# A change to a kernel

A Trainium2 kernel in raw Bass. Each change is traced through the code before it is run; then its result is given, and at the end why.

## The inputs

From the reference program:

~~~python
D_MODEL = 1024
BATCH = 1
SEQ = 256
DEPTH = 2
MEM_LEN = 256
GRID_W = 64
CHUNK = 128
Q_BLOCK = 128
EPS = 1e-6
GM_GROUPS = 4
GM_GROUP_DIM = 128
GM_WIDTH = GM_GROUPS * GM_GROUP_DIM
HEAD_DIM = 64
N_Q_HEADS = 8
N_KV_HEADS = 2
Q_PER_KV = N_Q_HEADS // N_KV_HEADS
ATT_WIDTH = N_Q_HEADS * HEAD_DIM
KV_WIDTH = N_KV_HEADS * HEAD_DIM
ROPE_THETA = 10000.0
MIX_WIDTH = GM_WIDTH + ATT_WIDTH
IN_WIDTH = 2 * GM_WIDTH + ATT_WIDTH + 2 * KV_WIDTH
SPLITS = (GM_WIDTH, 2 * GM_WIDTH, 2 * GM_WIDTH + ATT_WIDTH, 2 * GM_WIDTH + ATT_WIDTH + KV_WIDTH)
X_HEADS = 4
X_HEAD_DIM = D_MODEL // X_HEADS
N_EXPERTS = 16
EC_FACTOR = 2
EXPERT_FF = 1024
RWKV_HEADS = 8
RWKV_HEAD_DIM = 64
RWKV_DIM = RWKV_HEADS * RWKV_HEAD_DIM
DECAY_LORA = 64
ICLR_LORA = 64
GATE_LORA = 128
LNX_EPS = 64e-5
MLA_HEADS = 8
QK_NOPE_DIM = 64
QK_ROPE_DIM = 32
V_HEAD_DIM = 64
Q_LORA_RANK = 256
KV_LORA_RANK = 128
NEG_INF = -1e30
FFN_DIM = 2816
CONV_WIDTH = 3
NORM_EPS = 1e-6
MAX_POS_OFFSET = 1024
def setup_inputs(seed=0):
    out = dict(first_inputs(seed))
    for name, value in second_inputs(seed + 1).items():
        if name != "x":
            out[name + "_2"] = value
    return out
def setup_inputs(seed=0):
    import zlib
    import numpy as np
    out = dict(_drawn_inputs(seed))
    spreads = {}
    factors = {'xattn_norm_g': 4.088,
     'attn_norm_2': 2.767,
     'iclr_base_2': 2.971,
     'lnx_w_2': 6.483,
     'lnx_b_2': 6.608,
     'q_norm_2': 8.0,
     'kv_norm_2': 7.12,
     'conv_b_2': 3.676,
     'final_norm_2': 7.883,
     'ffn_norm_2': 2.969}
    for name, (base, spread) in spreads.items():
        noise = np.random.default_rng([zlib.crc32(name.encode()), seed]).standard_normal(out[name].shape)
        drawn = base * np.exp(spread * noise) if base else spread * noise
        out[name] = jnp.asarray(drawn.astype(out[name].dtype))
    for name, factor in factors.items():
        out[name] = (out[name] * factor).astype(out[name].dtype)
    return out
~~~

## The kernel

This version passes the check below. Parts that the changes do not touch are left out, as marked.

~~~python
import math
import numpy as np
import concourse.bass as bass
from concourse import mybir
from concourse.alu_op_type import AluOpType as ALU
F32 = mybir.dt.float32
F32R = mybir.dt.float32r
I32 = mybir.dt.int32
ACT = mybir.ActivationFunctionType
AX = mybir.AxisListType
P = 128
D = 1024
KD = D // P
T = 256
NT = T // P
L = 2
EPS = 1e-6
BANK = 512
GM_W, GM_G = 512, 4
NQ, NKV, HD = 8, 2, 64
HEADS_QK = NQ + NKV
XH, XD = 4, 256
# ... lines 23 to 35 left out
NF = FFN // P
# ... lines 37 to 77 left out
    at = 0
# ... lines 79 to 90 left out
        at, width = CONST_COLS[name]
# ... lines 92 to 126 left out
    cols, at = {}, 0
# ... lines 128 to 174 left out
def group(name, pre=(), first=(), mid=(), second=(), post=(), later=None):
    layers = [first] * (L - 1) + [first if later is None else later]
    GROUPS[name] = (pre, *layers, mid, *[second] * L, post)
group("mem", pre=[("mem_loaded", 16 * NT)], first=[("memory_weights_loaded", 64)], later=[], mid=[("down_rows_loaded", 16)])
group("ident", pre=[("ident_loaded", 16)])
group("lead2", second=[("w_in2_lead", 16)])
group("tables", pre=[("tables_loaded", 48)])
group("x0", pre=[("x0_loaded", 16)])
group("x1", pre=[("x1_loaded", 16)])
group("lead", first=[("w_in_lead", 16)])
group("lead_rows", pre=[("w_in1_lead_rows", 16)], mid=[("w_in_lead_rows", 16), ("w_in2_lead_rows", 16)])
group("lead_hi", pre=[("lead1_hi", 3)], mid=[("lead_hi", 1), ("lead2_hi", 1)])
group("lead_lo", pre=[("lead1_lo", 3)], mid=[("lead_lo", 1), ("lead2_lo", 1)])
group("last_down", first=[("last_down_half", 16)])
for n, c in (("m_sq", 2), ("m_rstd", 1), ("m_mean", 1), ("m_T", 4), ("m_cols_a", 4)):
    group(n, pre=[(n, c)])
group("soon", pre=[("soon0_loaded", 16)], first=[("soon1_loaded", 16)], second=[("soon2_loaded", 16)])
group("soon_set", first=[("par1_set", 1)], second=[("par2_set", 1)])
group("late", first=[("late1_loaded", 16)], second=[("late2_loaded", 16)])
group("first_gate", first=[("first_gate_loaded", 16 * GATE_SLOTS), ("third_gate_loaded", 16 * (GATE_SLOTS + 1))])
group("first_rows", first=[("x_summed", 1), ("first_rows_used", 1)])
group("up_rows", first=[("third_up_rows_loaded", 16)])
group("second_up", first=[("second_up_loaded", 16)], later=[("second_up_loaded", 32)])
# ... lines 198 to 207 stand in the diff
             ("h3_rstd", 1)],
      mid=[("f1_rstd", 1)], second=[("n1_rstd", 1), ("l_rstd", 1), ("n2_rstd", 1)],
      post=[("f2_rstd", 2)])
group("norm_mean",
      first=[("h1_mean", 1), ("k_mean", 1), ("q_mean", 1), ("v_mean", 1), ("br_mean", 1), ("h2_mean", 1), ("h3_mean", 2)],
# ... lines 213 to 219 stand in the diff
group("factors_act", second=[("n1_spread", 1), ("n2_spread", 1)])
group("factors_dve", second=[("n1_diag", 1), ("n2_diag", 1)])
group("gain_set", mid=[("gain_set", 1), ("bscale", 1)])
group("rw_in", second=[("rw_in", SHIFT_TILES // 2)])
group("up_in", second=[("up_in", NUP)])
group("norm_T", first=[("h1_T", 4), ("br_T", 4), ("h2_T", 4), ("h3_T", 4)],
      later=[("h1_T", 4), ("bg_T", 2), ("ba_T", 2), ("h2_T", 4), ("h3_T", 4)],
      second=[("n1_T", 4), ("l_T", 2), ("n2_T", 4)])
group("norm_cols_a", first=[("h1_cols_a", KD), ("br_cols_a", KD), ("h2_cols_a", KD), ("h3_cols_a", 4)],
      later=[("h1_cols_a", KD), ("bg_cols_a", 4), ("ba_cols_a", 4), ("h2_cols_a", KD), ("h3_cols_a", 4)],
      second=[("n1_cols_a", KD), ("l_cols", 3), ("n2_cols_a", KD)])
group("norm_cols_d", first=[("h1_cols_d", KD), ("br_cols_d", KD), ("h2_cols_d", KD), ("h3_cols_d", 4)],
      later=[("h1_cols_d", KD), ("bg_cols_d", 4), ("ba_cols_d", 4), ("h2_cols_d", KD), ("h3_cols_d", 4)],
      second=[("n1_cols_d", KD), ("n1_whole", 1), ("n2_cols_d", KD)])
group("mix_pe", first=[("qkv_full", 4), ("gm_u_full", 2), ("qk_T", 3), ("gm_v_full", 2), ("mix_full", 2)],
      later=[("qkv_full", 4), ("gm_v_full", 2), ("qk_T", 3), ("mix_full", 2), ("gm_u_full", 2)])
group("mix_act", first=[("q_squares", 2), ("k_squares", 2), ("u_gelu", 2), ("q_cols", 2), ("v_gelu", 2)],
      later=[("q_squares", 2), ("k_squares", 2), ("v_gelu", 2), ("q_cols", 2), ("u_gelu", 2)])
group("mix_dve", first=[("q_rows", 2), ("k_rows", 2), ("k_ss", 1), ("q_rot", 1), ("q_ss", 1), ("k_rot", 1), ("k_cols", 1),
                        ("gm_rows", 2 * GM_G)],
      later=[("q_rows", 2), ("k_rows", 2), ("k_ss", 1), ("q_rot", 1), ("q_ss", 1), ("k_rot", 1), ("k_cols", 1), ("gm_sum", 2),
             ("u_raw", 2), ("gm_rows", 2)])
group("gqa_pe_scores", first=[("sc_full", 2)], second=[("s2_full", 4)])
group("gqa_pe_turn", first=[("pT_full", 8)], second=[("p2_T", 6)])
group("gqa_pe_out", first=[("at_full", 2)], second=[("o2_full", 2)])
group("gqa_act_exp", first=[("sc_exp", 2 * NQ)], second=[("s2_exp", 2 * MH)])
group("gqa_act_cols", first=[("pT_a", 4)], second=[("p2_cols_a", 3)])
# ... lines 247 to 255 stand in the diff
group("mem_pe", first=[("xq_full", 4), ("xs_full", 2), ("xpT_full", 4), ("xo_full", 4)],
      later=[("xq_full", 3), ("xsa_full", 2), ("xq3_full", 1), ("xpTa_full", 2), ("xsb_full", 2), ("xoa_full", 2), ("xpTb_full", 2),
             ("xob_full", 2)])
group("mem_act", first=[("xq_cols", 4), ("xs_exp", NT * XH), ("xpT_a", 2), ("xo_cols_a", 4)],
      later=[("xq_cols", 3), ("xsa_exp", 4), ("xq3_cols", 1), ("xpTa_a", 1), ("xsb0_exp", 2), ("xoa0_hi", 1), ("xsb1_exp", 2),
             ("xoa1_hi", 1), ("xpTb_a", 1), ("xob_hi", 2)])
group("memk_pe", first=[("xk_full", 4), ("xv0_full", 2), ("xv1_full", 1), ("xv2_full", 1)])
group("memk_act", first=[("xk_cols", 3), ("xv0_rows", 2), ("xv1_rows", 1), ("xv2_rows", 1)],
      later=[("xk_cols", 4), ("xv0_rows", 2), ("xv1_rows", 1), ("xv2_rows", 1)])
group("memk_dve", first=[("xk0_cols", 1)], later=[])
group("mem_scale", first=[("xs_scale", 1)])
group("mem_dve", first=[("xs_max", 2), ("xp_rows", 2), ("xpT_d", 2), ("xo_cols_d", 4)],
      later=[("xsa_max", 2), ("xpa_rows", 2), ("xpTa_d", 1), ("xsb_max", 2), ("xoa_lo", 2), ("xpb_rows", 2), ("xpTb_d", 1),
             ("xob_lo", 2)])
group("route_pe", first=[("router_parts", 1), ("router_full", 1), ("aff_T", 1), ("top_T", 1)])
group("route_act", first=[("router_exp", 2)])
group("x_perm", first=[("x_perm", 4)])
group("route_dve", first=[("router_rows", 1), ("router_max", 1), ("aff_rows", 1), ("top_found", 1), ("topc_set", 1)])
group("acc_full", first=[("acc_full", 2)])
for n in ("onehot", "gated", "tok_full", "tok_rows", "tokens_T", "pick_T", "gu_full", "gu_T", "tok_cols", "hid_cols", "pick", "gate_silu",
          "dn_rows_a", "dn_rows_d"):
    group(n, first=[(n, E)])
group("dn_full", first=[("dn_full", 2 * E)])
group("gu_rows", first=[("gu_rows", E + 1)])
group("start_dve", pre=[("warm_set", 1), ("m_rows", 2), ("m_cols_d", 4), ("rope_ang", 1)])
group("rope_act", mid=[("rope_set", 2)])
for n, c in (("rw_full", 7), ("kk_full", 2), ("lat_full", 2), ("lora_full", 4), ("kk_root", 2), ("kk_sq", 1), ("kk_unit", 1), ("lat_rows", 2)):
    group(n, second=[(n, c)])
# ... lines 284 to 290 left out
    group(n, second=[(n, c)])
# ... lines 292 to 330 left out
    def at(self, signal, l, k=None):
        sem, layers = self.of[signal]
        _, start, n = layers[l]
        k = n if k is None else k
        assert 0 <= k <= n, signal
        return sem, start + k
# ... lines 337 to 345 left out
def allocate(nc, ctx):
# ... lines 347 to 353 left out
    m.xn = sb("xn", NT, D)
    hT_at = -(-nc.sbuf_base // 32) * 32
    m.hT = sb("hT", KD, T)
# ... lines 357 to 362 left out
    m.stat = sb("stat", 256)
# ... lines 364 to 368 left out
    m.extra = sb("extra", SLAB)
# ... lines 370 to 373 left out
    m.at, m.prev = m.s.at, m.s.prev
    def const(name):
        at, width = CONST_COLS[name]
# ... lines 377 to 380 left out
        at, width = cols[name]
# ... lines 382 to 408 left out
    xk, xv = m.extra[:, 0:KD * T], m.extra[:, KD * T:KD * T + NT * D]
# ... lines 410 to 418 left out
    extra_rows = m.extra[:, :].rearrange("p (c n) -> p c n", n=D)
# ... lines 420 to 422 left out
    m.second_up_rows = (m.hT[:, :, :].rearrange("p k n -> p (k n)").rearrange("p (c n) -> p c n", n=D), m.x[:, :, :])
# ... lines 424 to 440 left out
    flat = m.xn[:, :, :].rearrange("p t d -> p (t d)")
# ... lines 442 to 451 left out
    m.S = view(NCH - 2, PAIRS, HD, at=9536)
# ... lines 453 to 461 left out
    m.kmT = m.xn[:, :, :].rearrange("p t (h b) -> p (t h) b", b=T)
    m.pm = (view(MH, P, at=after_lat + 2 * PAIRS * T), m.hT[:, :, :])
    m.pmT = m.xn[:, :, :].rearrange("p t (h k b) -> p (t h) k b", k=2, b=P)
# ... lines 465 to 488 left out
    m.fin2 = m.hT[:, 0:4, :].rearrange("p k n -> p (k n)")
# ... lines 490 to 496 left out
def act_high_columns(m, act, dst, gain, full, base, done, banks=range(4), bank=0, k0=0):
    for b in banks:
        act.wait_ge(full, base + b + 1)
        for k in (2 * b, 2 * b + 1):
            m.nc.scalar.activation(dst[:, k0 + k, :], m.ps[:, bank + b, (k % 2) * T:(k % 2 + 1) * T], ACT.Copy,
                                   scale=gain[:, k0 + k:k0 + k + 1]).then_inc(done, 1)
# ... lines 503 to 514 left out
def act_squares(m, act, src, junk, sums, scale, done):
    for s, j, c in zip(src, junk, sums):
        m.nc.scalar.activation(j, s, ACT.Square, scale=scale, accum_out=c).then_inc(done, 1)
# ... lines 518 to 529 left out
def act_columns(m, act, dst, gain, full, base, done, bank):
    for b in (0, 1):
        act.wait_ge(full, base + b + 1)
        for k in (2 * b, 2 * b + 1):
            m.nc.scalar.activation(dst[:, k, :], m.ps[:, bank + b, (k % 2) * T:(k % 2 + 1) * T], ACT.Copy,
                                   scale=gain[:, k:k + 1]).then_inc(done, 1)
# ... lines 536 to 570 left out
def scalar_memory_squares(m, act):
    act.wait_ge(*m.at("mem_loaded", 0))
    act.wait_ge(*m.at("h1_sq", 0))
    act_squares(m, act, [m.mem_rows[:, t, :] for t in range(NT)], [m.xn[:, t, :] for t in range(NT)],
# ... lines 575 to 578 left out
def gpsimd_rstd(m, pool, l, name, squares, c, width, eps):
    at = CONST_COLS["eps"][0] + eps
    out = m.stat[:, 64 + c:64 + c + width]
    pool.wait_ge(*m.at(squares, l))
    m.nc.gpsimd.tensor_tensor(out, m.stat[:, c:c + width], m.con[:, at:at + width], ALU.add).then_inc(m.s(name + "_mean"), 1)
    pool.wait_ge(*m.at(name + "_mean", l))
    m.nc.gpsimd.tensor_tensor(out, out, m.const("neg_half").to_broadcast([P, width]), ALU.pow).then_inc(m.s(name + "_rstd"), 1)
def gpsimd_rstd_halves(m, pool, l, name, squares):
    eps = CONST_COLS["eps"][0]
    first, second, sums, out = m.stat[:, 0:2], m.stat[:, 2:4], m.stat[:, 66:68], m.stat[:, 64:66]
    pool.wait_ge(*m.at(squares, l, 2))
    m.nc.gpsimd.tensor_tensor(sums, first, m.con[:, eps:eps + NT], ALU.add).then_inc(m.s(name + "_mean"), 1)
    pool.wait_ge(*m.at(squares, l, 4))
    pool.wait_ge(*m.at(name + "_mean", l, 1))
    m.nc.gpsimd.tensor_tensor(sums, sums, second, ALU.add).then_inc(m.s(name + "_mean"), 1)
# ... lines 594 to 607 left out
def x_ready(m, eng, l, half):
# ... lines 609 to 611 left out
    else:
        eng.wait_ge(*m.at("x_routed_a", l - 1, half + 1))
# ... lines 614 to 616 left out
def sync_first(m, sp, l):
# ... lines 618 to 650 left out
    if l == 0:
        sp.dma_start(m.extra[:, :].rearrange("p (c n) -> p c n", n=D), expert("w_up", 1, 0)).then_inc(m.s("second_up_loaded"), 16)
# ... lines 653 to 665 left out
    def into_slots(first, names, e, held, parts=2, skipped=0):
# ... lines 667 to 740 left out
    for nh, loaded in ((0, m.s("last_down_half")), (1, m.landed[LAST_SLOT])):
# ... lines 742 to 749 left out
        first, i = g.w_in, IN_SLAB[q]
    elif q < g.h_xq:
        first, i = g.w_out, q - g.h_out
    elif q < g.h_xv:
        first, i = g.w_xq, (q - g.h_xq) // 2
    elif q < g.h_xo:
        first, i = g.w_xv, (q - g.h_xv) // 2
    else:
        first, i = g.w_xo, XO_ORDER[l][q - g.h_xo][0]
# ... lines 759 to 765 left out
    at = part * size
# ... lines 767 to 781 left out
def tensor_first(m, pe, l):
    nc, ps, at = m.nc, m.ps, m.at
# ... lines 784 to 793 left out
    def into_residual(first, q0, cols, half_cols, full, next_columns, second_bank_read=None):
# ... lines 795 to 947 left out
        nh, kh = OUT_ORDER[l][i]
# ... lines 949 to 964 left out
    if l:
# ... lines 966 to 983 left out
        pe_columns(m, m.xn, m.s("bg_T"), range(2), bank=6)
        attended(1)
        pe.wait_ge(*at("at_rows", l, 1))
        out_of_branches(0)
        pe.wait_ge(*at("ba_xn", l))
        pe_columns(m, m.xn, m.s("ba_T"), range(2), bank=2, k0=4)
# ... lines 990 to 1014 left out
    pe_columns(m, m.xn, m.s("br_T"))
# ... lines 1016 to 1090 left out
    nc, ps, at, s, g = m.nc, m.ps, m.at, m.s, DENSE[l]
# ... lines 1092 to 1135 left out
        nh, kh = XO_ORDER[l][i]
# ... lines 1137 to 1180 left out
def tensor_experts(m, pe, l, release, free_released, next_columns):
    nc, ps, at, s = m.nc, m.ps, m.at, m.s
# ... lines 1183 to 1190 left out
    for half in range(2):
# ... lines 1192 to 1196 left out
        for g in range(4):
            k = 4 * half + g
            ins = mm(ps[CAP * g:CAP * g + CAP, 4, 0:T], router[:, (k - g % 2) * E:(k - g % 2) * E + CAP], m.hT[:, k, :],
# ... lines 1200 to 1225 left out
    def gather(n, behind_up=True):
        pe.wait_ge(s("onehot"), n)
        for t in range(NT):
            for g in range(4):
                ins = mm(ps[CAP * g:CAP * g + CAP, 2, 0:T], m.onehot[:, t, :], m.xn[:, t, g * T:(g + 1) * T],
# ... lines 1231 to 1269 left out
    def expert(e, first=False, second=False, third=False, last=False):
# ... lines 1271 to 1302 left out
        if last:
            last_gate_up(n, w, slab_landed)
        for k in range(0 if last else KD):
# ... lines 1306 to 1321 left out
        if not last:
            gather(n + 1, behind_up=not second)
        pe.wait_ge(m.s("gu_rows"), n + l + (1 if last else 0))
        if l == 0 and FIRST_JOB <= e < FIRST_JOB + JOBS:
            pe.wait_ge(*memory_job_read(m, e - FIRST_JOB))
        if last:
# ... lines 1328 to 1333 left out
        for c in range(0 if last else 4):
            ins = nc.tensor.transpose(ps[:, 0, c * P:(c + 1) * P], m.gu[:, c::4], m.ident)
        ins.then_inc(m.s("gu_T"), 1)
        if not last:
# ... lines 1338 to 1340 left out
        if not last:
# ... lines 1342 to 1350 left out
        def combine(nh, used):
# ... lines 1352 to 1357 left out
            if last:
# ... lines 1359 to 1362 left out
        for nh in range(2):
            ins = down_rows(0, nh)
        ins.then_inc(m.free[4], 1)
        if last:
# ... lines 1367 to 1387 left out
    expert(0, first=True)
    expert(1, second=True)
# ... lines 1390 to 1415 left out
    expert(E - 1, last=True)
def norm_squares(m, act, x_ready, done, junk=None):
    sem, count = x_ready
    for t in range(NT):
        act.wait_ge(sem, count - (NT - 1 - t))
        act_squares(m, act, [m.x[:, t, :]], [(m.xn if junk is None else junk)[:, t, :]], [m.stat[:, t:t + 1]], D ** -0.5, done)
def two(bank):
    return bank.rearrange("p (a b) -> p a b", b=T)
S_MAX, S_SUM, S_INV = 128, 144, 160
S_XMAX, S_XSUM, S_XINV = 176, 184, 192
S_RMAX, S_RSUM, S_RINV = 200, 202, 204
S_XSCALE = 224
S_BOTH = 226
S_WARM = 228
def scalar_mix(m, act, l, split, gelu):
    nc, ps, at, s = m.nc, m.ps, m.at, m.s
# ... lines 1432 to 1444 left out
    act_squares(m, act, [m.vg[:, t, :] for t in range(NT)], [m.xn[:, t, 0:GM_W] for t in range(NT)],
                [col(4 + t) for t in range(NT)], GM_W ** -0.5, s("v_sq"))
    for t in range(NT):
# ... lines 1448 to 1450 left out
        for j in range(NQ):
            h = 4 * (j // 2 % 2) + 2 * (j % 2) + j // 4
            go(m.p[l][:, j, :], two(ps[:, score_bank(t) + j // 2, :])[:, j % 2, :], ACT.Exp, bias=col(S_MAX + NQ * t + j),
               scale=col(96 + NQ * t + h), accum_out=col(S_SUM + NQ * t + h)).then_inc(s("sc_exp"), 1)
# ... lines 1455 to 1460 left out
    def branch_squares(t, br):
        part = slice(br * GM_W, (br + 1) * GM_W)
        go(m.xn[:, t, part], m.merged[l][:, t, part], ACT.Square, scale=GM_W ** -0.5,
# ... lines 1464 to 1467 left out
    for t in range(NT):
        act.wait_ge(*at("at_rows", l, t + 1))
# ... lines 1470 to 1484 left out
def scalar_mix_later(m, act, l, split, gelu):
    nc, ps, at, s, g = m.nc, m.ps, m.at, m.s, DENSE[l]
    go = nc.scalar.activation
    col = lambda c: m.stat[:, c:c + 1]
    def exponentials(t, js):
        for j in js:
            h = 4 * (j // 2 % 2) + 2 * (j % 2) + j // 4
            go(m.p[l][:, j, :], two(ps[:, score_bank(t) + j // 2, :])[:, j % 2, :], ACT.Exp, bias=col(S_MAX + NQ * t + j),
               scale=col(96 + NQ * t + h), accum_out=col(S_SUM + NQ * t + h)).then_inc(s("sc_exp"), 1)
# ... lines 1494 to 1498 left out
    def branch_squares(t, br, done):
        part = slice(br * GM_W, (br + 1) * GM_W)
        go(m.xn[:, t, part], m.merged[l][:, t, part], ACT.Square, scale=GM_W ** -0.5,
# ... lines 1502 to 1505 left out
    act_squares(m, act, [m.vg[:, t, :] for t in range(NT)], [m.xn[:, t, 0:GM_W] for t in range(NT)],
# ... lines 1507 to 1516 left out
    for t in range(NT):
        act.wait_ge(*at("u_raw", l, t + 1))
        go(m.ug[:, t, :], m.ug[:, t, :], ACT.Gelu_apprx_tanh, scale=col(64 + t)).then_inc(s("u_gelu"), 1)
# ... lines 1520 to 1530 left out
    for t in range(NT):
        act.wait_ge(*at("at_rows", l, t + 1))
# ... lines 1533 to 1541 left out
def scalar_first(m, act, l):
    nc, ps, at, s = m.nc, m.ps, m.at, m.s
    go = nc.scalar.activation
    col = lambda c: m.stat[:, c:c + 1]
    def high_columns(dst, src, gain):
        return go(dst, src, ACT.Copy, scale=gain)
# ... lines 1548 to 1575 left out
    act_squares(m, act, [m.x[:, t, :] for t in range(NT)], [m.xn[:, t, :] for t in range(NT)], [col(t) for t in range(NT)],
                D ** -0.5, s("h1_sq"))
    def squares(q0, n, t, b, done):
        act.wait_ge(*at("q_rows" if n == BANK else "k_rows", l, t + 1))
        go(m.qk_sq[:, t, q0:q0 + n], ps[:, b + t, 0:n], ACT.Square, scale=col(64 + t)).then_inc(s(done), 1)
    def gelu(dst, full, b, done):
        for t in range(NT):
            act.wait_ge(*at(full, l, t + 1))
            go(dst[:, t, :], ps[:, b + t, :], ACT.Gelu_apprx_tanh, scale=col(64 + t)).then_inc(s(done), 1)
# ... lines 1585 to 1605 left out
    def expert_order(half):
        part = slice(half * BANK, (half + 1) * BANK)
        act.wait_ge(*at("h3_sq", l, 2 * half + 2))
        for t in range(NT):
            go(m.xn[:, t, part].rearrange("p (c i) -> p i c", c=4), m.x[:, t, part].rearrange("p (i c) -> p i c", c=4), ACT.Copy)\
# ... lines 1611 to 1613 left out
    for half in range(2):
# ... lines 1615 to 1618 left out
        act_squares(m, act, [m.x[:, t, part] for t in range(NT)], [m.xn[:, t, part] for t in range(NT)],
# ... lines 1620 to 1624 left out
    for t in range(NT):
        go(m.aff[:, t, :], ps[:, 5, t * E:(t + 1) * E], ACT.Exp, bias=col(S_RMAX + t), scale=col(64 + t), accum_out=col(S_RSUM + t))\
# ... lines 1627 to 1660 left out
def scalar_memory(m, act, l, split):
    nc, ps, at, s = m.nc, m.ps, m.at, m.s
# ... lines 1663 to 1680 left out
    for t in range(NT):
        act.wait_ge(*at("xs_max", l, t + 1))
        for h in range(XH):
            go(m.xp[:, t, h, :], two(ps[:, 4 + 2 * t + h // 2, :])[:, h % 2, :], ACT.Exp, bias=col(S_XMAX + XH * t + h),
               scale=col(S_XSCALE + t), accum_out=col(S_XSUM + XH * t + h)).then_inc(s("xs_exp"), 1)
# ... lines 1686 to 1697 left out
def scalar_memory_pairs(m, act, l, split):
    nc, ps, at, s, g = m.nc, m.ps, m.at, m.s, DENSE[l]
# ... lines 1700 to 1704 left out
    def exponentials(pair, t, ready, done):
        act.wait_ge(*at(ready, l, t + 1))
        for i in range(2):
            h = 2 * pair + i
            go(m.xp[:, t, h, :], two(ps[:, XS_BANKS[pair][t], :])[:, i, :], ACT.Exp, bias=col(S_XMAX + XH * t + h),
               scale=col(S_XSCALE + t), accum_out=col(S_XSUM + XH * t + h)).then_inc(s(done), 1)
# ... lines 1711 to 1737 left out
def scalar_routed(m, act, l, nh):
    act.wait_ge(*m.at("acc_full", l, nh + 1))
    m.nc.scalar.activation(m.x[:, 0, nh * BANK:(nh + 1) * BANK], m.ps[:, 4 + 2 * nh, :], ACT.Copy).then_inc(m.s("x_routed_a"), 1)
# ... lines 1741 to 1755 left out
def expert_columns(m, eng, l, done, b, scaled):
    eng.wait_ge(*m.at("h3_T", l, b + 1))
    for k in (2 * b, 2 * b + 1):
        scaled(m.hT[:, k, :], m.ps[:, b, (k % 2) * T:(k % 2 + 1) * T], m.par1("ffn_g")[:, k:k + 1]).then_inc(m.s(done), 1)
def gpsimd_first(m, pool, l):
    at, s = m.at, m.s
# ... lines 1762 to 1782 left out
def add_into_x(m, dve, full, base, done, halves=(0, 1)):
    for i in range(2 * halves[0], 2 * halves[-1] + 2):
        nh, t = i // 2, i % 2
        dve.wait_ge(full, base + i + 1)
        xs = m.x[:, t, nh * BANK:(nh + 1) * BANK]
        m.nc.vector.tensor_tensor(xs, xs, m.ps[:, 4 + i, :], ALU.add).then_inc(done, 1)
# ... lines 1789 to 1808 left out
def vector_mix(m, dve, l):
    v, ps, at, s = m.nc.vector, m.ps, m.at, m.s
# ... lines 1811 to 1841 left out
    def turn(t, h0, h1):
# ... lines 1843 to 1852 left out
        return v.tensor_tensor(y1, y1, t1, ALU.add)
# ... lines 1854 to 1865 left out
    for t in range(NT):
        dve.wait_ge(*at("qkv_full", l, 2 + t + 1))
        scale = m.stat[:, 64 + t:65 + t]
        v.scalar_tensor_tensor(by_heads(m.raw[:, t, BANK:BANK + NKV * HD]), by_heads(ps[:, 6 + t, 0:NKV * HD]), scale,
                               k_g.to_broadcast([P, NKV, HD]), ALU.mult, ALU.mult)
        v.tensor_scalar(m.raw[:, t, BANK + NKV * HD:], ps[:, 6 + t, NKV * HD:2 * NKV * HD], scale, None, ALU.mult)\
# ... lines 1872 to 1876 left out
    v.tensor_reduce(ss_k, sq[:, :, NQ:], axis=AX.X, op=ALU.add).then_inc(s("k_ss"), 1)
# ... lines 1878 to 1882 left out
    v.tensor_reduce(ss_q, sq[:, :, 0:NQ], axis=AX.X, op=ALU.add).then_inc(s("q_ss"), 1)
# ... lines 1884 to 1918 left out
    def attended(t):
# ... lines 1920 to 1924 left out
        v.tensor_tensor(m.merged[l][:, t, GM_W:].rearrange("p (h d) -> p h d", d=HD),
                        ps[:, score_bank(t), :].rearrange("p (h d) -> p h d", d=HD), bc(inv, HD), ALU.mult)\
            .then_inc(s("at_rows"), 1)
# ... lines 1928 to 1932 left out
    if l:
        value_norm()
        maxima(0)
        for t in range(NT):
            dve.wait_ge(*at("mix_full", l, t + 1))
            for g in range(GM_G):
                part = slice(g * P, (g + 1) * P)
                ins = v.tensor_scalar(m.merged[l][:, t, part], ps[:, t, part], m.par1("b_s")[:, g:g + 1], None, ALU.add)
# ... lines 1941 to 1954 left out
        def branch_rows(br, name):
            part = slice(br * GM_W, (br + 1) * GM_W)
            dve.wait_ge(*at(name + "_rstd", l))
            for t in range(NT):
                c = 70 + 2 * br + t
                v.tensor_scalar(m.xn[:, t, part], m.merged[l][:, t, part], m.stat[:, c:c + 1], None, ALU.mult)\
# ... lines 1961 to 1984 left out
    for t in range(NT):
        dve.wait_ge(*at("mix_full", l, t + 1))
        for g in range(GM_G):
            part = slice(g * P, (g + 1) * P)
            v.scalar_tensor_tensor(m.merged[l][:, t, part], ps[:, 5 + t, part], m.par1("b_s")[:, g:g + 1], m.ug[:, t, part],
                                   ALU.add, ALU.mult).then_inc(s("gm_rows"), 1)
# ... lines 1991 to 1993 left out
    for t in range(NT):
        for br in range(2):
            part = slice(br * GM_W, (br + 1) * GM_W)
            c = 70 + 2 * t + br
            v.tensor_scalar(m.xn[:, t, part], m.merged[l][:, t, part], m.stat[:, c:c + 1], None, ALU.mult).then_inc(s("br_xn"), 1)
# ... lines 1999 to 2007 left out
    v, ps, at, s = m.nc.vector, m.ps, m.at, m.s
# ... lines 2009 to 2025 left out
def vector_memory_scores(m, dve, l, split):
    v, ps, at, s = m.nc.vector, m.ps, m.at, m.s
# ... lines 2028 to 2055 left out
    v.tensor_tensor(m.memT, m.mem_hi[:, :, :], m.mem_lo[:, :, :], ALU.add).then_inc(s("mem_whole"), 1)
def vector_memory_pairs(m, dve, l, split):
    v, ps, at, s, g = m.nc.vector, m.ps, m.at, m.s, DENSE[l]
# ... lines 2059 to 2105 left out
def vector_route(m, dve, l):
    v, ps, at, s = m.nc.vector, m.ps, m.at, m.s
# ... lines 2108 to 2133 left out
    v.tensor_tensor_scan(slots, m.const("ones")[0:E, 0:1].to_broadcast([E, T]), m.mask[0:E], 0.0, ALU.mult, ALU.add)
# ... lines 2135 to 2150 left out
def vector_experts(m, dve, l):
    v, ps, at, s = m.nc.vector, m.ps, m.at, m.s
# ... lines 2153 to 2160 left out
    def expert(e, last=False):
# ... lines 2162 to 2164 left out
        if not last:
# ... lines 2166 to 2174 left out
        if last:
# ... lines 2176 to 2181 left out
            v.tensor_tensor(m.up_cols, m.up_cols, both[0], ALU.add)
            dve.drain()
        dve.wait_ge(s("gate_silu"), n)
        v.tensor_tensor(m.hid.rearrange("p c h n -> p c (h n)"), m.sil, m.up_cols if last else up, ALU.mult).then_inc(s("hid_cols"), 1)
        if last:
# ... lines 2187 to 2191 left out
    expert(E - 1, last=True)
# ... lines 2193 to 2198 left out
def vector_between(m, dve):
# ... lines 2200 to 2202 left out
    for t in range(NT):
        m.nc.vector.scalar_tensor_tensor(m.x[:, t, :], m.x[:, t, :], m.stat[:, 80 + t:81 + t], m.fin1, ALU.mult, ALU.mult)\
            .then_inc(m.s("x_first"), 1)
def scalar_between(m, act):
    x_ready(m, act, L, 1)
    act_squares(m, act, [m.x[:, t, :] for t in range(NT)], [m.xn[:, t, :] for t in range(NT)],
                [m.stat[:, 16 + t:17 + t] for t in range(NT)], D ** -0.5, m.s("f1_sq"))
def gpsimd_between(m, pool):
    pool.wait_ge(m.s("gu_full"), (L - 1) * E + 3)
    pool.dma_start(m.fin1, m.d["fix"][:, 2 * KD:2 * KD + D]).then_inc(m.s("fin1_loaded"), 16)
    gpsimd_rstd(m, pool, 0, "f1", "f1_sq", 16, NT, 0)
# ... lines 2214 to 2228 left out
    every, first, second = slice(0, KD), slice(0, KD // 2), slice(KD // 2, KD)
# ... lines 2230 to 2272 left out
def tensor_second(m, pe, l):
    nc, ps, at, s = m.nc, m.ps, m.at, m.s
# ... lines 2275 to 2336 left out
    for t in range(NT):
# ... lines 2338 to 2344 left out
        for k in range(KD):
            ins = mm(ps[:, 3 + t, QL:LAT], m.hT[:, k, tokens], keys[:, k, :], start=k == 0, stop=k == KD - 1)
# ... lines 2347 to 2367 left out
    def merged_columns(half):
        pe.wait_ge(*at("merged", l, 2 * (half + 1)))
        pe_columns(m, m.xn, s("merged_T"), (2 * half, 2 * half + 1))
    def branch(j, h, i, columns):
        nh, t = i // 2, i % 2
# ... lines 2373 to 2379 left out
    for h in range(2):
        pe.wait_ge(*at("branch_lo", l, h + 1))
        for i in (0, 2, 1, 3):
            if h == 0 and i < NT:
                pe.wait_ge(*at("o2_cols", l, i + 1))
# ... lines 2385 to 2397 left out
    for j in range(4):
        nh, kh = j // 2, j % 2
        if j < 2:
            pe.wait_ge(*at("merged_cols_d", l, 2 * (j + 1)))
        if j == 3:
            pe.wait_ge(*at("h_mixed", l, 2))
# ... lines 2404 to 2418 left out
    def first_up():
        pe.wait_ge(*at("w_lo", l, 1))
        w = [a.rearrange("p (k n) -> p k n", k=KD) for a in ffn_half(m, l, 0)[:2]]
        for half in range(2):
            for c in range(2):
                if c and half == 0:
                    pe.wait_ge(*at("h_mixed", l))
# ... lines 2426 to 2479 left out
def first_ready(m, eng, l, half):
    if l == 0:
        x_ready(m, eng, L, half)
    else:
        eng.wait_ge(*m.at("h_ffn", l - 1, 2 * half + 2))
# ... lines 2485 to 2507 left out
    at = 0
# ... lines 2509 to 2523 left out
def gate_rows_split(m):
    room = m.ring_lo[:, PLAN2[W_GATES].slot]
    return room[:, 0:SLAB // 2], room[:, SLAB // 2:], m.hT[:, :, :].rearrange("p k n -> p (k n)")
# ... lines 2527 to 2531 left out
def tensor_rwkv(m, pe, l, landed, used):
    nc, ps, at, s, M = m.nc, m.ps, m.at, m.s, m.mat
    mm = nc.tensor.matmul
    tiles = [(p, t) for p in range(PAIRS) for t in range(NT)]
    def wait(signal, k=None):
        pe.wait_ge(*at(signal, l, k))
    def fill(point):
        for i in range(*GATE_FILLS[point]):
# ... lines 2540 to 2547 left out
            if j < EXACT_GATES:
# ... lines 2549 to 2551 left out
                ins = mm(out, m.hT[:, k, tokens], w[:, k, :], start=k == 0, stop=k == KD - 1)
# ... lines 2553 to 2682 left out
    def outputs(g, lhs, rhs, first, last):
        for p, t in tiles[4 * g:4 * g + 4]:
            c0 = (p % 2) * T + t * P
            for h in range(2):
                ins = mm(ps[h * HD:(h + 1) * HD, 4 + g, c0:c0 + P], lhs(p, t, h), rhs[:, unit(p, t, h), :],
                         start=first(p, t), stop=last, skip_group_check=True)
# ... lines 2689 to 2744 left out
    nc, ps, at, s = m.nc, m.ps, m.at, m.s
# ... lines 2746 to 2870 left out
def scalar_second(m, act, l):
    nc, ps, at, s = m.nc, m.ps, m.at, m.s
# ... lines 2873 to 2899 left out
    if l == 0:
# ... lines 2901 to 2904 left out
        norm_squares(m, act, at("x_first", 0), s("n1_sq"), m.xn)
    else:
        norm_squares(m, act, at("h_ffn", l - 1), s("n1_sq"))
# ... lines 2908 to 2911 left out
    for q, banks in SHIFT_ORDER:
        if q < H_OUT2:
            split_in(q)
        for b in banks:
            act.wait_ge(*at("rw_in", l, b + 1))
            for i in (2 * b, 2 * b + 1):
                go(shift_tile(m, i), half_bank(m, SHIFT_BANKS[b], i % 2), ACT.Copy, scale=col(S_MU + i)).then_inc(s("rw_scaled"), 1)
    def lat_rows(t):
        act.wait_ge(*at("lat_full", l, t + 1))
        go(m.lat[:, t, :], ps[:, 3 + t, 0:LAT], ACT.Copy, scale=factor_col(m, l, t)).then_inc(s("lat_rows"), 1)
# ... lines 2922 to 2940 left out
    go(m.C, m.C, ACT.Exp, scale=-1.0).then_inc(s("decays"), 1)
    act.wait_ge(*at("lat_rows", l))
    act.wait_ge(*at("kk_unit", l))
    junk = m.lat_junk
    for t in range(NT):
        for i, part in enumerate((slice(0, QL), slice(QL, QL + KVL))):
            n = part.stop - part.start
            go(junk[:, t * (QL + KVL) + part.start:t * (QL + KVL) + part.stop], m.lat[:, t, part], ACT.Square,
               scale=n ** -0.5, accum_out=col(10 + 2 * t + i)).then_inc(s("l_sq"), 1)
    scalar_rwkv(m, act, l, lambda: split_out(0))
    for c in range(3):
# ... lines 2952 to 2954 left out
        go(m.latT[:, c, :], half_bank(m, 2 + c // 2, c % 2), ACT.Copy, scale=gain).then_inc(s("l_cols"), 1)
    def masks():
        act.wait_ge(*at("bonus_in", l))
        for dst, src, scale in ((m.ident_r[:, :], m.ident, 1.0), (m.causal_r[:, 0, :], m.ident, 0.0),
                                (m.causal_r[:, 1, :], m.const("causal"), 1.0),
                                (m.of_head, m.ident[:, 0:P:CH // 2].unsqueeze(2).to_broadcast([P, 2 * PAIRS, HD]), 1.0)):
            go(dst, src, ACT.Copy, scale=scale).then_inc(s("mask_set"), 1)
# ... lines 2962 to 2967 left out
    for b in range(2):
        act.wait_ge(*at("y_mid", l, b + 1))
        go(m.LW[:, 2 * b:2 * b + 2, :], m.y[:, 2 * b:2 * b + 2, :], ACT.Square, scale=HD ** -0.5).then_inc(s("gn_sq"), 1)
# ... lines 2971 to 2989 left out
    for i, (t, h0, h1) in enumerate(mla_parts()):
# ... lines 2991 to 2994 left out
        for h in range(h0, h1):
            go(m.pm[t][:, h, 0:(t + 1) * P], mla_scores(m, t)[:, h, :], ACT.Exp, bias=col(S_MAX + MH * t + h), scale=QKD ** -0.5,
# ... lines 2997 to 3007 left out
    for i in range(PAIRS):
        go(m.y[:, i, :], m.y[:, i, :], ACT.Identity, scale=m.par2("lnx_w")[:, i:i + 1], bias=m.par2("lnx_b")[:, i:i + 1])\
# ... lines 3010 to 3036 left out
    norm_squares(m, act, at("h_mixed", l), s("n2_sq"), m.xn)
    for j in range(NUP):
# ... lines 3039 to 3044 left out
        for c in range(2):
            f = 2 * j + c
            go(m.cb[:, j % 2, c, :], half_bank(m, up_bank(j, 0), c), ACT.Identity, bias=m.par2("conv_b")[:, f:f + 1],
               scale=m.par2("conv_w")[:, 2 * NF + f:2 * NF + f + 1]).then_inc(s("up_base"), 1)
# ... lines 3049 to 3076 left out
def scalar_rwkv(m, act, l, split_first_out):
    ps, at, s, M = m.ps, m.at, m.s, m.mat
    go = m.nc.scalar.activation
    rows = [0]
    def wait(signal, k=None):
        act.wait_ge(*at(signal, l, k))
    def gate_rows(point):
        for n in range(rows[0], gates_done(point)):
            j, t = n // 2, n % 2
            wait("gates_full", n + 1)
            go(m.sg[:, t, j * BANK:(j + 1) * BANK], ps[:, 6 + t, :], ACT.Sigmoid, scale=factor_col(m, l, t))\
# ... lines 3088 to 3140 left out
def gpsimd_second(m, pool, l):
    at, s = m.at, m.s
# ... lines 3143 to 3149 left out
    gpsimd_rstd(m, pool, l, "n1", "n1_sq", 0, NT, 0)
    gpsimd_rstd(m, pool, l, "l", "l_sq", 10, 2 * NT, 0)
    gpsimd_rstd(m, pool, l, "n2", "n2_sq", 0, NT, 0)
    pool.dma_start(m.soon[:, :], m.d["soon"][l + L + 1]).then_inc(s("soon2_loaded"), 16)
def vector_rope(m, dve):
# ... lines 3155 to 3165 left out
    for step in (magic, -magic):
        dve.drain()
        v.tensor_scalar(turns, turns, step, None, ALU.add)
    c1 = 6.28125
    c2 = float(np.float32(round((2 * math.pi - c1) * 2 ** 20) / 2 ** 20))
    for part in (c1, c2, 2 * math.pi - c1 - c2):
        dve.drain()
        v.scalar_tensor_tensor(sin, turns, -part, sin, ALU.mult, ALU.add)
# ... lines 3174 to 3181 left out
    v.tensor_scalar(cos, cos, -1.0, math.pi / 2, ALU.mult, ALU.add).then_inc(m.s("rope_ang"), 1)
def tiles_bc(par):
    return bc(par, T)
def vector_second(m, dve, l):
    v, ps, at, s = m.nc.vector, m.ps, m.at, m.s
# ... lines 3187 to 3189 left out
    def spread(scale, diag, done):
        for t in range(NT):
            ins = v.tensor_scalar(diag[:, t, :], m.ident, scale(t), None, ALU.mult)
# ... lines 3193 to 3210 left out
    v.tensor_tensor(m.hT[:, :, :], m.n1_hi[:, :, :], m.n1_lo[:, :, :], ALU.add).then_inc(s("n1_whole"), 1)
    dve.wait_ge(*at("n1_spread", l))
    for q, banks in SHIFT_ORDER:
# ... lines 3214 to 3218 left out
        for b in banks:
            dve.wait_ge(*at("rw_in", l, b + 1))
            dve.wait_ge(*at("rw_scaled", l, 2 * b + 2))
            for i in (2 * b, 2 * b + 1):
                dst = shift_tile(m, i)
                stt(dst[:, 1:], half_bank(m, SHIFT_BANKS[b], i % 2)[:, 0:T - 1], m.par2("mu")[:, i:i + 1], dst[:, 1:],
                    ALU.mult, ALU.add).then_inc(s("rw_cols"), 1)
# ... lines 3226 to 3237 left out
    for i in range(PAIRS):
        v.tensor_tensor_scan(m.C[:, i, :], m.const("scan"), m.LW[:, i, :], 0.0, ALU.mult, ALU.add).then_inc(s("log_c"), 1)
# ... lines 3240 to 3245 left out
    stt(m.K, m.sq, 1.0, m.K, ALU.add, ALU.mult)
# ... lines 3247 to 3260 left out
    for i in range(4):
        nh, t = i // 2, i % 2
# ... lines 3263 to 3266 left out
        v.tensor_tensor(m.xn[:, t, nh * BANK:(nh + 1) * BANK], m.m1[:, 0, :], m.m1[:, 1, :], ALU.add).then_inc(s("merged"), 1)
# ... lines 3268 to 3271 left out
    add_into_x(m, dve, *at("out3_full", l, 0), s("h_mixed"), (0,))
# ... lines 3273 to 3281 left out
    add_into_x(m, dve, *at("out3_full", l, 0), s("h_mixed"), (1,))
# ... lines 3283 to 3286 left out
    for j in range(NUP):
# ... lines 3288 to 3296 left out
        for back in (1, 2):
            for c in range(2):
                f = (2 - back) * NF + 2 * j + c
                dst = m.cb[:, j % 2, c, back:]
                ins = stt(dst, half_bank(m, up_bank(j, 0), c)[:, 0:T - back], m.par2("conv_w")[:, f:f + 1], dst, ALU.mult, ALU.add)
# ... lines 3302 to 3306 left out
        dve.wait_ge(*at("up_gelu", l, j + 1))
        dve.wait_ge(*at("up_full", l, 2 * j + 2))
        gated = m.cb[:, j % 2]
        v.tensor_tensor(gated, gated, two(ps[:, up_bank(j, 1), :]), ALU.mult)
        if j:
            split(2 * j + 3)
        dve.drain()
        v.tensor_copy(m.act_hi[:, 2 * j:2 * j + 2, :], gated)
        dve.drain()
        v.tensor_tensor(m.act_lo[:, 2 * j:2 * j + 2, :], gated, m.act_hi[:, 2 * j:2 * j + 2, :], ALU.subtract)\
            .then_inc(s("up_act"), 1)
    if l + 1 < L:
        vector_second_par(m, dve, l + 1)
    for q in range(2 * NUP + 2, 2 * NUP + NF // 2):
        split(q)
    for i, b in enumerate(DOWN_ORDER[l]):
        nh, t = b // 2, b % 2
        if l + 1 < L and i == 3:
            vector_first_low(m, dve, l + 1, (0, 1))
# ... lines 3326 to 3331 stand in the diff
    dve_low_columns(m, dve, m.n1_lo, m.n1_hi, first_gain(m, l), *m.at("n1_cols_a", l, 0), m.s("n1_cols_d"), banks)
def vector_split2(m, dve, l, q):
    dve.wait_ge(*m.at("w2_hi", l, q + 1))
    low(m, *half2(m, l, q)).then_inc(m.s("w2_lo"), 1)
def vector_second_par(m, dve, l):
    vector_set_par(m, dve, l, "soon2_loaded", "par2_set")
    m.nc.vector.tensor_scalar(m.stat[:, S_MU:S_MU + SHIFT_TILES], m.par2("mu"), -1.0, 1.0, ALU.mult, ALU.add)\
        .then_inc(m.s("mu_set"), 1)
def scale_tokens(m, b):
    bank = two(m.ps[:, b, :])
    return m.nc.vector.tensor_tensor(bank, bank, m.factors[:, :].unsqueeze(1).to_broadcast([P, 2, T]), ALU.mult)
def vector_rwkv(m, dve, l):
    v, ps, at, s, M = m.nc.vector, m.ps, m.at, m.s, m.mat
    tt, stt = v.tensor_tensor, v.scalar_tensor_tensor
    def wait(signal, k=None):
        dve.wait_ge(*at(signal, l, k))
    def bank(b):
        return ps[:, b, :].rearrange("p (u s) -> p u s", s=CH)
    def chunk_mask(name, b, mask):
# ... lines 3351 to 3370 left out
    wait("l_sq")
# ... lines 3372 to 3376 left out
    tt(M["ID"], M["D"], eye, ALU.add).then_inc(s("prod_masked"), 1)
# ... lines 3378 to 3388 left out
    tt(M["ID"], bank(0), M["ID"], ALU.add).then_inc(s("inv_d"), 1)
    wide_mask(4, m.Arb, 1)
    wait("inv_full", 6)
    tt(M["D2"], bank(1), eye, ALU.add).then_inc(s("inv_d"), 1)
    wait("inv_full", 7)
    wait("inv_d", 3)
    tt(M["ID"], bank(2), M["ID"], ALU.add).then_inc(s("inv_d"), 1)
# ... lines 3396 to 3401 left out
    tt(M["DT"], bank(2), M["DT"], ALU.add).then_inc(s("inv_d"), 1)
# ... lines 3403 to 3409 left out
    for g in range(2):
        wait("q_full", g + 1)
        rr = m.C[:, 2 * g:2 * g + 2, :]
        tt(rr, two(ps[:, 4 + g, :]), rr, ALU.add).then_inc(s("q_set"), 1)
# ... lines 3414 to 3420 left out
    for c in range(CT):
        ins = tt(chunk(m.G, c), inner(c), m.const("eye64").unsqueeze(1).to_broadcast(tall), ALU.add)
# ... lines 3423 to 3434 left out
    for c in range(1, NCH - 1):
        for g in range(2):
            wait("state_full", 2 * (c - 1) + g + 1)
            for i in range(2):
                p, c0 = 2 * g + i, (c % 2) * P + i * HD
                ins = stt(m.S[:, c - 1, p, :], ps[:, g, c0:c0 + HD], m.ends[:, p, c:c + 1], m.H[:, p, c, :], ALU.mult, ALU.add)
# ... lines 3441 to 3444 left out
def vector_rwkv_out(m, dve, l):
    v, ps, at, s = m.nc.vector, m.ps, m.at, m.s
    tt = v.tensor_tensor
    dve.wait_ge(*at("y_scaled", l))
    tt(m.y, m.y, m.E1, ALU.add)
# ... lines 3450 to 3462 left out
def vector_mla(m, dve, l):
    v, ps, at, s = m.nc.vector, m.ps, m.at, m.s
    tt = v.tensor_tensor
    for b in range(2):
        dve.wait_ge(*at("gn_full", l, b + 1))
        yb = m.y[:, 2 * b:2 * b + 2, :]
        v.scalar_tensor_tensor(yb, two(ps[:, b, :]), -1.0 / HD, yb, ALU.mult, ALU.add).then_inc(s("y_mid"), 1)
# ... lines 3470 to 3484 left out
    tt(x2, tmp[2], tmp[3], ALU.add)
# ... lines 3486 to 3512 left out
    maximum(1)
    normalise(0)
    maximum(2)
    normalise(1)
    maximum(3)
    dve.wait_ge(*at("p2_T", l, 2))
    mla_prob_columns(m, v.tensor_copy, 0, 1).then_inc(s("p2_cols_d"), 1)
    normalise(2)
    normalise(3)
    dve.wait_ge(*at("o2_full", l, 1))
    for j in (2, 3):
        dve.wait_ge(*at("p2_T", l, 3 + j))
        mla_prob_columns(m, v.tensor_copy, 1, j).then_inc(s("p2_cols_d"), 1)
    for t in range(NT):
        tokens = slice(t * P, (t + 1) * P)
        dve.wait_ge(*at("o2_hi", l, t + 1))
        tt(m.o2_lo[:, :, tokens], ps[:, O2_BANKS[t], :].rearrange("p (i b) -> p i b", b=P), m.o2_hi[:, :, tokens], ALU.subtract)\
            .then_inc(s("o2_cols"), 1)
        if t == 0:
# ... lines 3532 to 3541 stand in the diff
    at = CONST_COLS["eps"][0]
    for t in range(NT):
        out = m.stat[:, 66 + t:67 + t]
# ... lines 3545 to 3561 stand in the diff
       "w_q_up_2", "w_kv_up_2", "w_out_rwkv_2", "w_out_mla_2", "w_out_2", "w_ffn_up_2", "w_ffn_down_2")
def build(nc, d, out):
    from contextlib import ExitStack
    with ExitStack() as ctx:
        m = allocate(nc, ctx)
        m.d = d
        block = ctx.enter_context(nc.Block())
        @block.sync
        def _(sp):
            sync_start(m, sp)
            for l in range(L):
                sync_first(m, sp, l)
            for l in range(L):
                sync_second(m, sp, l)
            sync_end(m, sp, out)
        @block.gpsimd
        def _(pool):
            gpsimd_start(m, pool)
            for l in range(L):
# ... lines 3581 to 3616 left out
~~~

## The check

Each version is built for the chip and then run in the instruction-level simulator with its race detector on. The run must end, and the outputs must be finite and agree with the reference within bounds. A version can fail by a data race, a semaphore race, a deadlock, NaN or inf, wrong values, a read of memory that it has not written, or a refusal by the build. The simulator fills memory that was never written with NaN and refuses most reads of bytes that still belong to an earlier tile.

## Change 1, to the kernel above

~~~diff
--- before.py
+++ after.py
@@ -198,10 +198,10 @@
 group("second_up_rows", first=[("second_up_rows_loaded", 32)])
 group("second_down", first=[("second_down_loaded", 16)])
 group("fin", mid=[("fin1_loaded", 16)], post=[("fin2_loaded", 16)])
-group("store", post=[("out_stored", 32)])
+group("store", post=[("out_stored", 48)])
 group("norm_sq", first=[("h1_sq", 2), ("v_sq", 2), ("br_sq", 4), ("h2_sq", 2), ("h3_sq", 4)],
       later=[("h1_sq", 2), ("v_sq", 2), ("bg_sq", 2), ("ba_sq", 2), ("h2_sq", 2), ("h3_sq", 4)],
-      mid=[("f1_sq", 2)], second=[("n1_sq", 2), ("l_sq", 4), ("n2_sq", 2)], post=[("f2_sq", 2)])
+      mid=[("f1_sq", 2)], second=[("n1_sq", 2), ("l_sq", 4), ("n2_sq", 2)], post=[("f2_sq", 3)])
 group("norm_rstd",
       first=[("h1_rstd", 1), ("k_rstd", 1), ("q_rstd", 1), ("v_rstd", 1), ("br_rstd", 1), ("h2_rstd", 1), ("h3_rstd", 1)],
       later=[("h1_rstd", 1), ("k_rstd", 1), ("q_rstd", 1), ("v_rstd", 1), ("bg_rstd", 1), ("ba_rstd", 1), ("h2_rstd", 1),
@@ -213,7 +213,7 @@
       later=[("h1_mean", 1), ("k_mean", 1), ("q_mean", 1), ("v_mean", 1), ("bg_mean", 1), ("ba_mean", 1), ("h2_mean", 1),
              ("h3_mean", 2)],
       mid=[("f1_mean", 1)], second=[("n1_mean", 1), ("l_mean", 1), ("n2_mean", 1)],
-      post=[("f2_mean", 2)])
+      post=[("f2_mean", 3)])
 group("norm_xn", first=[("v_norm", 2), ("br_xn", 4)], later=[("v_norm", 2), ("bg_xn", 2), ("ba_xn", 2)],
       second=[("l_norm", 4)])
 group("factors_pe", second=[("n1_factors", 1), ("n2_factors", 1)])
@@ -247,9 +247,9 @@
 group("gqa_dve_max", first=[("sc_max", 2)], second=[("s2_max", 4)])
 group("gqa_dve_cols", first=[("pT_d", 4)], second=[("p2_cols_d", 3)])
 group("mla_dve_rows", second=[("p2_rows", 4)])
-group("gqa_dve_out", first=[("at_rows", 2)], second=[("o2_cols", 2)])
+group("gqa_dve_out", first=[("at_rows", 2)], second=[("o2_cols", 2)], post=[("y_product", 4)])
 group("res_pe", first=[("out1_full", 4), ("out2_full", 4)], second=[("out3_full", 4), ("down_full", 4)])
-group("x_act", first=[("x_routed_a", 2)])
+group("x_act", first=[("x_routed_a", 2)], post=[("y_half", 1)])
 group("x_dve", first=[("x_routed_d", 2)])
 group("res_dve", first=[("x_mixed", 4), ("x_attended", 4)],
       mid=[("x_first", 2)], second=[("h_mixed", 4), ("h_ffn", 4)], post=[("y_final", 2)])
@@ -3326,6 +3326,8 @@
         dve.wait_ge(*at("down_full", l, i + 1))
         xs = m.x[:, t, nh * BANK:(nh + 1) * BANK]
         stt(xs, ps[:, 4 + b, :], m.stat[:, 64 + t:65 + t], xs, ALU.mult, ALU.add).then_inc(s("h_ffn"), 1)
+        if l == L - 1:
+            vector_gained(m, dve, t, nh)
         if l + 1 < L and i == 1:
             vector_split2(m, dve, l + 1, 0)
 def vector_first_low(m, dve, l, banks):
@@ -3532,10 +3534,26 @@
             dve.wait_ge(*at("gn_rows", l))
             tt(m.y, m.y, m.A, ALU.mult).then_inc(s("y_unit"), 1)
     vector_split_branch(m, dve, l, 1)
+def half_row(a, t, nh):
+    return a[:, t, nh * BANK:(nh + 1) * BANK]
+def vector_gained(m, dve, t, nh):
+    if t == 0 and nh == 0:
+        dve.wait_ge(*m.at("fin2_loaded", 0))
+    dve.drain()
+    m.nc.vector.tensor_tensor(half_row(m.xn, t, nh), half_row(m.x, t, nh), m.fin2[:, nh * BANK:(nh + 1) * BANK], ALU.mult)\
+        .then_inc(m.s("y_product"), 1)
 def scalar_end(m, act):
-    for t in range(NT):
-        act.wait_ge(*m.at("h_ffn", L - 1, 2 * t + 2))
-        act_squares(m, act, [m.x[:, t, :]], [m.xn[:, t, :]], [m.stat[:, t:t + 1]], D ** -0.5, m.s("f2_sq"))
+    junk = m.extra[:, 0:2 * D]
+    act.wait_ge(*m.at("h_ffn", L - 1, 2))
+    act_squares(m, act, [m.x[:, 0, :]], [junk[:, 0:D]], [m.stat[:, 0:1]], D ** -0.5, m.s("f2_sq"))
+    for nh in range(2):
+        act.wait_ge(*m.at("h_ffn", L - 1, 3 + nh))
+        act_squares(m, act, [half_row(m.x, 1, nh)], [junk[:, D + nh * BANK:D + (nh + 1) * BANK]], [m.stat[:, 1 + nh:2 + nh]], D ** -0.5,
+                    m.s("f2_sq"))
+    act.wait_ge(*m.at("y_product", 0))
+    act.wait_ge(*m.at("f2_rstd", 0, 2))
+    last = half_row(m.xn, 1, 1)
+    m.nc.scalar.activation(last, last, ACT.Copy, scale=m.stat[:, 67:68]).then_inc(m.s("y_half"), 1)
 def gpsimd_end(m, pool):
     pool.wait_ge(*m.at("up_act", L - 1))
     pool.dma_start(m.fin2, m.d["fix"][:, 2 * KD + D:2 * KD + 2 * D]).then_inc(m.s("fin2_loaded"), 16)
@@ -3545,17 +3563,24 @@
         pool.wait_ge(*m.at("f2_sq", 0, t + 1))
         m.nc.gpsimd.tensor_tensor(out, m.stat[:, t:t + 1], m.con[:, at:at + 1], ALU.add).then_inc(m.s("f2_mean"), 1)
         pool.wait_ge(*m.at("f2_mean", 0, t + 1))
+        if t:
+            pool.wait_ge(*m.at("f2_sq", 0, 3))
+            m.nc.gpsimd.tensor_tensor(out, out, m.stat[:, 2:3], ALU.add).then_inc(m.s("f2_mean"), 1)
+            pool.wait_ge(*m.at("f2_mean", 0, 3))
         m.nc.gpsimd.tensor_tensor(out, out, m.const("neg_half"), ALU.pow).then_inc(m.s("f2_rstd"), 1)
 def vector_end(m, dve):
-    dve.wait_ge(*m.at("fin2_loaded", 0))
-    for t in range(NT):
-        dve.wait_ge(*m.at("f2_rstd", 0, t + 1))
-        m.nc.vector.scalar_tensor_tensor(m.xn[:, t, :], m.x[:, t, :], m.stat[:, 66 + t:67 + t], m.fin2, ALU.mult, ALU.mult)\
-            .then_inc(m.s("y_final"), 1)
+    dve.wait_ge(*m.at("f2_rstd", 0, 1))
+    dve.wait_ge(*m.at("y_product", 0))
+    m.nc.vector.tensor_scalar(m.xn[:, 0, :], m.xn[:, 0, :], m.stat[:, 66:67], None, ALU.mult).then_inc(m.s("y_final"), 1)
+    dve.wait_ge(*m.at("f2_rstd", 0, 2))
+    first = half_row(m.xn, 1, 0)
+    m.nc.vector.tensor_scalar(first, first, m.stat[:, 67:68], None, ALU.mult).then_inc(m.s("y_final"), 1)
 def sync_end(m, sp, out):
-    for t in range(NT):
-        sp.wait_ge(*m.at("y_final", 0, t + 1))
-        sp.dma_start(out[0, t * P:(t + 1) * P, :], m.xn[:, t, :]).then_inc(m.s("out_stored"), 16)
+    sp.wait_ge(*m.at("y_final", 0, 1))
+    sp.dma_start(out[0, 0:P, :], m.xn[:, 0, :]).then_inc(m.s("out_stored"), 16)
+    for nh, stored in ((0, m.at("y_final", 0, 2)), (1, m.at("y_half", 0))):
+        sp.wait_ge(*stored)
+        sp.dma_start(out[0, P:2 * P, nh * BANK:(nh + 1) * BANK], half_row(m.xn, 1, nh)).then_inc(m.s("out_stored"), 16)
     sp.wait_ge(*m.at("out_stored", 0))
     sp.wait_ge(*m.prev("soon2_loaded", L))
 BIG = ("x", "mem", "w_in", "w_out", "xattn_w_q", "xattn_w_kv", "xattn_w_o", "w_gate", "w_up", "w_down", "w_in_2",
~~~

### Trace

1. Hunks in order.
 - Group "store": `out_stored` 32 to 48.
 - Group "norm_sq": `f2_sq` 2 to 3. Group "norm_mean": `f2_mean` 2 to 3.
 - Group "gqa_dve_out" gains post `y_product` 4. Group "x_act" gains post `y_half` 1.
 - In the last layer's `h_ffn` loop, `vector_gained(m, dve, t, nh)` follows each `stt`.
 - New `half_row` and `vector_gained`: wait for fin2, drain, `xn half = x half * fin2 half`.
 - `scalar_end`: junk moves from `m.xn` to `m.extra[:, 0:2 * D]`, row 1 is squared in halves into stat 1 and 2, then ACT scales `xn[:, 1, 512:1024]` by stat 67.
 - `gpsimd_end`: for t=1, one more add, of stat 2.
 - `vector_end`: scales xn row 0 by stat 66 and the first half of row 1 by stat 67.
 - `sync_end`: three stores instead of two.

2. Counts. ACT increments `f2_sq` once for row 0 and once per half of row 1: 3. Pool increments `f2_mean` at t=0 (1), at t=1 (2), and after the stat 2 add (3). `f2_rstd` stays at one per t: 2. `y_product` gets one increment for each of four values of i: 4. `y_final` gets two in `vector_end`: 2. `y_half` gets 1. Three stores of 16 make 48. Each agrees with its group, and every `at(..., k)` keeps k at or below n, so `assert 0 <= k <= n` holds.

3. Can the shared semaphores be met by the wrong increment? `y_product` shares its semaphore with `at_rows` and `o2_cols`, both incremented by VectorE instructions; in layer L-1 the last `o2_cols` comes in the MLA part, before the down loop on the same engine. `y_half` shares with `x_routed_a`, incremented by ScalarE in `scalar_routed`. Each semaphore keeps one producing engine, and the post part starts above all earlier values. The Trainium skill's page on PSUM says that the ScalarE and VectorE queues are strict FIFO and that an increment attached to an engine instruction fires on its completion. A wait for a post value therefore needs every earlier increment. No ambiguous wait appears.

4. Order in the down loop. `DOWN_ORDER` is left out. The old `scalar_end` waited `h_ffn` 2 for row 0 and 4 for row 1, which needs both row 0 halves in the first two places, so {0, 2} and then {1, 3}. The new code needs more: `3 + nh` for row 1 needs bank 1 at i=2 and bank 3 at i=3, and `if t == 0 and nh == 0` needs b=0 first. With (0, 2, 1, 3):
 - i=0: nh=0, t=0, waits fin2, `y_product` 1.
 - i=1: b=2, nh=1, t=0, `y_product` 2.
 - i=2: b=1, nh=0, t=1, `h_ffn` 3.
 - i=3: b=3, nh=1, t=1, `h_ffn` 4.
 All fit. The printed lines do not fix the order inside each pair. The branch loop in `tensor_second` uses `(0, 2, 1, 3)`, but it is another loop. This stays an unseen condition, not a found fault.

5. Same-engine read after write in `vector_gained`. The `stt` writes `m.x[:, t, half]` and the product reads it. `dve.drain()` stands between. The Trainium skill's page on the Vector engine says that the automatic flush after an op does not make this safe; here the drain is explicit. The product writes xn and the next `stt` writes another half of x, so nothing overlaps. At i=0 the fin2 wait precedes the drain on the same queue, and later halves inherit it.

6. Can the earlier fin2 wait deadlock? VectorE waits `fin2_loaded` at i=0. Pool issues that DMA after `up_act` at L-1, whose increments VectorE made before the down loop. Pool's printed work before it is the n2 rstd and the soon DMA, and n2 must already be served for the stat 64/65 values used here. `gpsimd_end` waits for `f2_sq` only after issuing the DMA. No cycle closes. fin2 occupies `m.hT[:, 0:4, :]`, 1024 floats; its DMA point is unchanged, so only the read moved earlier, and it is guarded.

7. Is xn free when VectorE writes the products? Old ACT junk went into xn row 0 after `h_ffn` 2 and row 1 after 4. New writes begin after `h_ffn` 1 for row 0 and after 3 for row 1's first half. Could down matmuls still read xn? In the old code row 0 was overwritten while the two row 1 banks could still be accumulating, so row 0 held no operand of those. The printed xn users of the second part include `kmT`, `pmT`, the merged rows turned by `pe_columns`, and the n1 and n2 square junk. The merged rows are consumed before `out3_full`, which VectorE waits on for `h_mixed`. The n2 junk is complete before `n2_sq`, hence before n2 rstd. The views over `flat` are left out, so row 1's occupancy during down bank 3 is supported only in part. No printed reader conflicts.

8. Is `m.extra[:, 0:2048]` free? The width is enough: `xk, xv` slice it to `KD * T + NT * D` = 4096 columns. Its printed users are `w_up` rows and memory keys/values, all in the first half. Does a second-layer weight or `act_hi`/`act_lo` view lie in it while PE still runs the row 1 down banks? Those definitions are left out. ACT's first junk write waits `h_ffn` 2, hence `down_full` 2, which orders PE work up to the second bank only. An operand of later banks there would race; none is printed. This is the largest unseen dependence.

9. ScalarE tail. Row 0 goes to junk 0..1023; the row 1 halves go to 1024..1535 and 1536..2047, disjoint. The accumulator columns are stat 0, 1, 2, while `h_ffn` reads 64 and 65, so they do not meet. Sources wait `h_ffn` 3 and 4. Then ACT waits `y_product` 4 and `f2_rstd` 2 and rescales in place with stat 67, already complete. Squares read x while VectorE's products read x too: two reads only. A per-partition scale on a Copy is used elsewhere in this kernel. Legal.

10. GpSimd tail. At t=1: wait `f2_sq` 2, stat 67 = stat 1 + eps; wait `f2_mean` 2 and `f2_sq` 3, stat 67 += stat 2; wait `f2_mean` 3, pow. Each half carries the scale `D ** -0.5` squared by Square, so the sum is the mean over 1024 plus eps once. Dependent steps each have a wait. All operands are SBUF columns, legal for GpSimd.

11. VectorE tail. Row 0 waits `f2_rstd` 1 and `y_product` 4. `xn[:, 1, 0:512]` waits `f2_rstd` 2. ACT writes `xn[:, 1, 512:1024]`, disjoint from it. Is every element scaled once? Row 0 entire, row 1 first half by VectorE, second half by ACT: yes. The result x·gain·rstd is the old product in another order, with rounding differences only. Exact in-place overlap has the read and write of each element at the same address.

12. Stores. SP waits `y_final` 1, `y_final` 2, then `y_half`, and the destinations are rows 0..127, then rows 128..255 in columns 0..511 and 512..1023: full and disjoint. `out_stored` is waited only at 48, the complete sum, so the Trainium skill's DMA page warning about intermediate values of a shared semaphore does not bite.

13. Weighing. Counts, dependent waits, arithmetic and store coverage close. What remains rests on left-out lines: the order inside `DOWN_ORDER[L - 1]` and the occupants of `m.extra` and xn row 1. The riskiest new access is ACT's junk in `m.extra`, guarded by `act.wait_ge(*m.at("h_ffn", L - 1, 2))`, with no printed second-half user. Should it fail, a data race there would be the likeliest form. The forecast is a pass.

Verdict before the run: it passes the check (chance of passing: 82 in 100).

### Result

The version passed the check. It also gave the right result on a Trainium2 chip.

## Why change 1 passed

A near version failed with a data race:

~~~text
RaceCondition: Single-core race (core 0)
READ(x) without proper synchronization with prior op WRITE(x) which is DVE instruction #1322, but this READ is only synchronized with DVE instructions through #1321.
Prior Instruction I-4348 : DVE TensorScalarPtr wait:S[res_pe]>=30 out=[dt.float32@x_set+512:[[2048, 128], [1, 512]]] in=[dt.float32@ps_set+3072:[[4096, 128], [1, 512]], dt.float32@stat_set+64:[[256, 128], [1, 1]], dt.float32@x_set+512:[[2048, 128], [1, 512]]] op0=AluOpType.mult reverse0=False op1=AluOpType.add reverse1=False apply_transpose=False is_tensor_scalar_addr=False is_scalar_tensor_tensor=True is_tensor_tensor_scan=False negate_second_output=False  update:S[res_dve]++1
[cut]
~~~

From that version to this one (the hunks that bear on the fault; one other is left out):

~~~diff
--- before.py
+++ after.py
@@ -248,10 +248,10 @@
 group("gqa_dve_cols", first=[("pT_d", 4)], second=[("p2_cols_d", 3)])
 group("mla_dve_rows", second=[("p2_rows", 4)])
-group("gqa_dve_out", first=[("at_rows", 2)], second=[("o2_cols", 2)])
+group("gqa_dve_out", first=[("at_rows", 2)], second=[("o2_cols", 2)], post=[("y_product", 4)])
 group("res_pe", first=[("out1_full", 4), ("out2_full", 4)], second=[("out3_full", 4), ("down_full", 4)])
 group("x_act", first=[("x_routed_a", 2)], post=[("y_half", 1)])
 group("x_dve", first=[("x_routed_d", 2)])
 group("res_dve", first=[("x_mixed", 4), ("x_attended", 4)],
-      mid=[("x_first", 2)], second=[("h_mixed", 4), ("h_ffn", 4)], post=[("y_product", 4), ("y_final", 2)])
+      mid=[("x_first", 2)], second=[("h_mixed", 4), ("h_ffn", 4)], post=[("y_final", 2)])
 group("mem_pe", first=[("xq_full", 4), ("xs_full", 2), ("xpT_full", 4), ("xo_full", 4)],
       later=[("xq_full", 3), ("xsa_full", 2), ("xq3_full", 1), ("xpTa_full", 2), ("xsb_full", 2), ("xoa_full", 2), ("xpTb_full", 2),
~~~

The easiest place to break was the semaphore that carries `y_product`. `vector_gained` runs inside the down loop, so its increments fall between those of `h_ffn`. Here `y_product` is in `gqa_dve_out`, apart from `res_dve`. There the earlier `o2_cols` increments come before the down loop on VectorE, and no `h_ffn` wait can count a product.

The near version put `("y_product", 4)` in the group `res_dve`, beside `h_ffn`. After the first `stt` and the first product the semaphore stood at the `h_ffn` base + 2, the value of `act.wait_ge(*m.at("h_ffn", L - 1, 2))`, with only one half of row 0 finished. The message names the missed writer: I-4348, DVE #1322, `out` at `x_set+512` and `ps_set+3072`, which is bank 6 = `4 + b` with b=2, so nh=1, t=0. It updates `res_dve`. The reader was ordered only through #1321, likely the first product; the reader itself is cut, likely ACT's square of `m.x[:, 0, :]`.

The deciding rule comes from the code: `at` returns `start + k`, a plain count in one semaphore, so phases sharing it must not interleave. One producing engine was not enough. One other hunk that differs between the two versions is left out above; its separate effect was not run.

The trace in hindsight. The forecast was right. Step 3 decided it: it placed the last `o2_cols` before the down loop, which rules out interleaving in `gqa_dve_out`. Its other ground, "Each semaphore keeps one producing engine", is true but also held in the near version, and the step never asked whether products could meet an `h_ffn` wait. Steps 4, 7 and 8 rested on left-out lines. For step 4, the message shows b=2 as the first missed `stt` after #1321, which likely makes it i=1, as supposed. The clean simulator run settles the doubts of steps 7 and 8 over xn and `m.extra` for the simulator, and the chip gave the right result.

To carry over. When new increments are inserted into a loop that already signals on a counted semaphore, check that they go to a semaphore whose other phases do not interleave with them; a single in-order producer does not stop them from meeting an older wait early.
